# A change to a kernel

A Trainium2 kernel in Tile. Each change is traced through the code before it is run; then its result is given, and at the end why.

## The inputs

From the reference program:

~~~python
D_MODEL = 1024
BATCH = 1
SEQ = 2048
DEPTH = 1
CHUNK = 64
CONV_A_GROUPS = 8
CONV_A_GROUP_DIM = D_MODEL // 16
CONV_A_DIM = CONV_A_GROUPS * CONV_A_GROUP_DIM
CONV_A_WIDTH = 3
DN_HEADS = 4
DN_HEAD_DIM = D_MODEL // 8
DN_DIM = DN_HEADS * DN_HEAD_DIM
DN_CONV_WIDTH = 4
MIX_DIM = CONV_A_DIM + DN_DIM
IN_PROJ_DIM = 3 * CONV_A_DIM + 4 * DN_DIM + 2 * DN_HEADS
N_GROUPS = 4
EXPERTS_PER_GROUP = 8
N_EXPERTS = N_GROUPS * EXPERTS_PER_GROUP
TOP_K = 2
EXPERT_FF = D_MODEL // 2
MOE_BLOCK = 128
EPS = 1e-6
kernel_name = "hybrid_conv_deltanet_hmoe_block"
_drawn_inputs = setup_inputs
def setup_inputs(seed: int = 0) -> dict:
    key = jax.random.key(seed)
    ks = jax.random.split(key, 18)
    f32 = jnp.float32
    def normal(k, shape, scale):
        return jax.random.normal(k, shape, f32) * scale
    def gain(k, shape):
        return 1.0 + 0.05 * jax.random.normal(k, shape, f32)
    dt = jnp.exp(jax.random.uniform(ks[7], (DEPTH, DN_HEADS), f32, math.log(1e-3), math.log(1e-1)))
    return {
        "x": normal(ks[0], (BATCH, SEQ, D_MODEL), 1.0),
        "mix_norm_g": gain(ks[1], (DEPTH, D_MODEL)),
        "w_in": normal(ks[2], (DEPTH, D_MODEL, IN_PROJ_DIM), D_MODEL ** -0.5),
        "conv_a_w": normal(ks[3], (DEPTH, CONV_A_WIDTH, CONV_A_DIM), CONV_A_WIDTH ** -0.5),
        "conv_a_norm_g": gain(ks[4], (DEPTH, CONV_A_DIM)),
        "dn_conv_w": normal(ks[5], (DEPTH, DN_CONV_WIDTH, 3 * DN_DIM), DN_CONV_WIDTH ** -0.5),
        "dn_a_log": jnp.log(jax.random.uniform(ks[6], (DEPTH, DN_HEADS), f32, 1.0, 16.0)),
        "dn_dt_bias": dt + jnp.log(-jnp.expm1(-dt)),
        "dn_norm_g": gain(ks[8], (DEPTH, DN_HEAD_DIM)),
        "w_out": normal(ks[9], (DEPTH, MIX_DIM, D_MODEL), MIX_DIM ** -0.5),
        "ffn_norm_g": gain(ks[10], (DEPTH, D_MODEL)),
        "router_group_w": normal(ks[11], (DEPTH, D_MODEL, N_GROUPS), D_MODEL ** -0.5),
        "router_expert_w": normal(ks[12], (DEPTH, D_MODEL, N_EXPERTS), D_MODEL ** -0.5),
        "w_gate": normal(ks[13], (DEPTH, N_EXPERTS, D_MODEL, EXPERT_FF), D_MODEL ** -0.5),
        "w_up": normal(ks[14], (DEPTH, N_EXPERTS, D_MODEL, EXPERT_FF), D_MODEL ** -0.5),
        "w_down": normal(ks[15], (DEPTH, N_EXPERTS, EXPERT_FF, D_MODEL), EXPERT_FF ** -0.5),
        "final_norm_g": gain(ks[16], (D_MODEL,)),
    }
def setup_inputs(seed=0):
    import zlib
    import numpy as np
    out = dict(_drawn_inputs(seed))
    spreads = {}
    factors = {}
    for name, (base, spread) in spreads.items():
        noise = np.random.default_rng([zlib.crc32(name.encode()), seed]).standard_normal(out[name].shape)
        drawn = base * np.exp(spread * noise) if base else spread * noise
        out[name] = __import__('jax').numpy.asarray(drawn.astype(out[name].dtype))
    for name, factor in factors.items():
        out[name] = (out[name] * factor).astype(out[name].dtype)
    return out
~~~

## The kernel

This version passes the check below. Parts that the changes do not touch are left out, as marked.

~~~python
from contextlib import ExitStack, nullcontext
import concourse.bass as bass
import concourse.tile as tile
from concourse import mybir
from concourse.bass import ds
from concourse._compat import with_exitstack
F32 = mybir.dt.float32
F16 = mybir.dt.float16
BF16 = mybir.dt.bfloat16
I32 = mybir.dt.int32
AF = mybir.ActivationFunctionType
OP = mybir.AluOpType
AX = mybir.AxisListType.X
PSUM = bass.MemoryType.PSUM
DRAM = bass.MemoryType.DRAM
P = 128
S = 2048
D = 1024
KT = D // P
NT = S // P
NB = 4
TB = S // NB
CB = TB // P
H = 4
EPS = 1e-6
WS = 64.0
NE = 32
FF = 512
def bc(ap, shape):
    return ap.to_broadcast(shape)
@with_exitstack
def hybrid_block(ctx, tc, x, mix_g, w_in, ca_w, ca_g, dn_w, a_log, dt_bias, dn_g, w_out,
# ... lines 33 to 35 left out
    V, A, G, T = nc.vector, nc.scalar, nc.gpsimd, nc.tensor
    consts = ctx.enter_context(tc.tile_pool(name="consts", bufs=1))
    dram = ctx.enter_context(tc.tile_pool(name="dram", bufs=1, space=DRAM))
# ... lines 39 to 41 left out
    jmp = consts.tile([P, P], F32, name="jmp")
    G.iota(jmp, pattern=[[1, P]], base=0, channel_multiplier=-1, allow_small_or_imprecise_dtypes=True)
    id32 = consts.tile([P, P], F32, name="id32")
    V.tensor_scalar(id32, jmp, 0.0, None, op0=OP.is_equal)
    id16 = consts.tile([P, P], F16, name="id16")
    G.tensor_scalar(id16, jmp, 0.0, None, op0=OP.is_equal)
    eps = consts.tile([P, 1], F32, name="eps")
    V.memset(eps, EPS)
    eps2 = consts.tile([P, 1], F32, name="eps2")
    V.memset(eps2, P * EPS * EPS)
    pcol = consts.tile([P, 73], F32, name="pcol")
    gw = consts.tile([P, KT], F32, name="gw")
    ydr = dram.tile([2, KT, P, S], F16, name="ydr")
    def weave(*parts):
        live = [[b + (e - b) * 0.5 / n, (e - b) / n, g] for g, n, b, e in parts if n]
        while live:
            m = min(live, key=lambda o: o[0])
            if next(m[2], 0) == 0:
                live.remove(m)
            m[0] += m[1]
    def seq(*gs):
        for g in gs:
            yield from g
    def prio(g, n):
        while True:
            with tc.high_priority(n):
                z = next(g, 0)
            if z == 0:
                return
            yield z
    def split(hi, lo, src, scale, eng=None):
        A.activation(hi, src, AF.Copy, scale=scale)
        (eng or V).scalar_tensor_tensor(lo, src, scale, hi, op0=OP.mult, op1=OP.subtract)
    def rsqrt(dst, src, scale, add=eps):
        A.activation(dst, src, AF.Ln, bias=add, scale=scale)
        A.activation(dst, dst, AF.Exp, scale=-0.5)
    with ExitStack() as ph1:
        cp = ph1.enter_context(tc.tile_pool(name="cp", bufs=1))
        hTp = ph1.enter_context(tc.tile_pool(name="hTp", bufs=1))
        wstp = ph1.enter_context(tc.tile_pool(name="wstp", bufs=2))
        whlp = ph1.enter_context(tc.tile_pool(name="whlp", bufs=6))
        accp = ph1.enter_context(tc.tile_pool(name="accp", bufs=2, space=PSUM))
        ahalo = cp.tile([P, 2], F32, name="ahalo")
        hT = [hTp.tile([P, 2, KT, TB], F16, name=f"hT{b}") for b in range(NB)]
        w_in_v = w_in[0].rearrange("(k p) c -> p k c", p=P)
        wbs = cp.tile([P, KT, 8], F32, name="wbs")
        wba = cp.tile([P, KT, 2, 8], F16, name="wba")
        ea = cp.tile([P, H], F32, name="ea")
        def load_w(c0):
            return halve_w(fetch_w(c0))
        def fetch_w(c0):
            st = wstp.tile([P, KT, P], F32, name="wst")
            nc.sync.dma_start(st, w_in_v[:, :, c0:c0 + P])
            return st
        def halve_w(st):
            w = whlp.tile([P, 2, KT, P], F16, name="whl")
            split(w[:, 0], w[:, 1], st, WS)
            return w
        def project(w, b):
            acc = accp.tile([P, TB], F32, name="acc")
            n = 0
            for k in range(KT):
                for i, j in ((0, 0), (0, 1), (1, 0)):
                    T.matmul(acc, w[:, i, k, :], hT[b][:, j, k, :], start=(n == 0), stop=(n == 3 * KT - 1))
                    n += 1
                    if n % 4 == 0:
                        yield 1
            return acc
        def slices(g, n):
            for _ in range(n):
                if next(g, 0) == 0:
                    return
                yield 1
# ... lines 115 to 129 left out
        if True:
            one = dn.enter_context(tc.tile_pool(name="one", bufs=1))
            lng = dn.enter_context(tc.tile_pool(name="lng", bufs=2))
            two = dn.enter_context(tc.tile_pool(name="two", bufs=2))
            dp = dn.enter_context(tc.tile_pool(name="dp", bufs=3, space=PSUM))
            rp = dn.enter_context(tc.tile_pool(name="rp", bufs=2, space=PSUM))
            op = dn.enter_context(tc.tile_pool(name="op", bufs=1, space=PSUM))
            gmix = one.tile([P, D], F32, name="gmix")
            nc.scalar.dma_start(gmix, mix_g[0:1, :].to_broadcast([P, D]))
            PSPL, PPIN, GPIN = 0,0,1
            def pin(ins, on):
                if on:
                    tc.keep_in_program_order(ins)
            def load_x(b, c):
                pool, tag = ((two, "cv"), (two, "cv"), (two, "raw"), (two, "raw"))[c] if b == 0 else (wstp, "wst")
                xt = pool.tile([P, D], F32, name="xt", tag=tag)
                nc.sync.dma_start(xt, x2[b * TB + c * P:b * TB + (c + 1) * P, :])
                return xt
            def prep(b, xs=None):
                ss = two.tile([P, CB], F32, name="ss")
                for c in range(CB):
                    xt = xs[c] if xs else load_x(b, c)
                    pool, tag = (whlp, "whl") if b else (lng, "kq")
                    hh = pool.tile([P, 2, D], F16, name="hh", tag=tag)
# ... lines 154 to 159 left out
                    for i in range(2):
                        pt = dp.tile([P, KT, P], F16, name="d")
# ... lines 162 to 166 left out
            def gate_cols(b):
                pb = dp.tile([P, CB, 2, 8], F32, name="d")
# ... lines 169 to 173 left out
                t8 = two.tile([P, CB, 8], F32, name="t8")
                A.activation(t8, pb[:, :, 1, :], AF.Copy, scale=1.0 / WS)
                ba = two.tile([P, CB, 8], F32, name="ba")
                V.scalar_tensor_tensor(ba, pb[:, :, 0, :], 1.0 / WS, t8, op0=OP.mult, op1=OP.add)
                yield 1
                g = cp.tile([P, 5, CB, H], F32, name=f"gates{b}")
# ... lines 180 to 185 left out
                z = two.tile([P, 5, CB, H], F32, name="sp")
# ... lines 187 to 200 left out
                pg = dp.tile([P, CB, H], F32, name="d")
# ... lines 202 to 205 left out
                g3 = two.tile([P, 3, CB * H], BF16, name="g3")
# ... lines 207 to 212 left out
                pt = dp.tile([48, P], BF16, name="d")
                pin(T.transpose(pt, g3.rearrange("p a b -> p (a b)"), idb), b and GPIN)
                gr = cp.tile([48, P], BF16, name=f"grow{b}")
                V.tensor_copy(gr, pt)
                gates[b] = (beta, nbeta, nG, eG, gr)
            dscr = dram.tile([H, NB, 2, CB, 8, 16, 16], F32, name="dscr")
            state = {}
            rawprev = {}
            def stage1(h, b, ws, X):
                raw = two.tile([P, 3, TB + 3], F32, name="raw")
# ... lines 223 to 229 left out
                halo = two.tile([P, 3, 3], F32, name="halo")
# ... lines 231 to 233 left out
                zr = lng.tile([P, TB], F32, name="zr", bufs=3)
                A.activation(zr, acc, AF.Copy, scale=1.0 / WS)
                cv = two.tile([P, CB, 3, P], F32, name="cv")
# ... lines 237 to 239 left out
                    def tap(j):
                        return raw[:, i, j:j + TB].rearrange("p (c t) -> p c t", t=P)
# ... lines 242 to 245 left out
                sg = one.tile([P, CB, 4, P], F32, name="sg")
# ... lines 247 to 256 left out
            SVN = 8
            def stage2(h, b, X):
# ... lines 259 to 261 left out
                q2 = lng.tile([P, CB, P], F32, name="q2")
                A.activation(q2, qT, AF.Square, scale=P * EPS ** 0.5)
                pk = dp.tile([P, CB, P], F32, name="d")
                for c in range(CB):
                    T.transpose(pk[:, c], kT[:, c], id32)
                kn = two.tile([P, 6, CB], F32, name="kn")
                junk = one.tile([P, P], F32, name="junk")
# ... lines 269 to 277 left out
                pG = dp.tile([P, CB, P], F32, name="d")
# ... lines 279 to 282 left out
                eG = one.tile([P, CB, P], F32, name="eG")
                A.activation(eG, pG, AF.Exp)
                T.matmul(pG, idb, bc(mneg[:, None, :], [P, CB, P]), start=False, stop=True, skip_group_check=True)
                DT = one.tile([P, CB, P], F32, name="DT")
                for c in range(CB):
                    A.activation(DT[:, c], pG[:, c], AF.Exp, bias=kn[:, 3, c:c + 1])
                eL = lng.tile([P, CB], F32, name="eL")
                A.copy(eL, eG[:, :, P - 1])
                kq = lng.tile([P, CB, 2, P], F32, name="kq")
                G.tensor_tensor(kq, cv[:, :, 0:2], bc(eG[:, :, None, :], [P, CB, 2, P]), op=OP.mult)
                kd = lng.tile([P, CB, P], F32, name="kd")
                V.tensor_tensor(kd, pk, bc(DT[:, :, P - 1:P], [P, CB, P]), op=OP.mult)
                yield 1
                E = two.tile([P, CB, P], F32, name="E")
                it = lng.tile([P, CB, P], F32, name="it")
                for c2 in range(2):
                    pk = dp.tile([P, 2, 2, P], F32, name="d")
# ... lines 300 to 311 left out
                fs = two.tile([32, 16, 16], F32, name="fs")
                nc.sync.dma_start(fs, de.rearrange("c k j i -> (c k) j i"))
                pt = dp.tile([P, CB, P], F32, name="d")
                for c in range(CB):
                    T.transpose(pt[:, c], cv[:, c, 2, :], id32)
                vt = lng.tile([P, CB, P], F32, name="vt")
                V.tensor_tensor(vt, pt, bc(kn[:, 2, :, None], [P, CB, P]), op=OP.mult)
                yield 1
                Ts = two.tile([32, 16, 16], F32, name="Ts")
                G.tensor_copy(Ts, id16r)
                pr = one.tile([32, 256], F32, name="pr")
# ... lines 323 to 330 left out
                d2 = two.tile([P, CB, 16], F32, name="d2")
# ... lines 332 to 335 left out
            def stage3(h, b, X):
# ... lines 337 to 340 left out
                Tm = one.tile([P, CB, P], F32, name="Tm")
# ... lines 342 to 344 left out
                U = lng.tile([P, CB, P], F32, name="U")
                V.transpose(U.rearrange("p c t -> p (c t)"), Tm.rearrange("p c t -> p (c t)"))
                def part(a, q):
                    return a.rearrange("p (g q w) -> p g q w", q=2, w=16)[:, :, q]
                py = dp.tile([P, CB, P // 2], F32, name="d")
# ... lines 350 to 355 left out
                px = dp.tile([P, CB, P // 2], F32, name="d")
# ... lines 357 to 362 left out
                py = dp.tile([P, CB, 32], F32, name="d")
# ... lines 364 to 370 left out
                px = dp.tile([P, CB, 32], F32, name="d")
# ... lines 372 to 378 left out
                pt = dp.tile([h2, CB, h2], F32, name="d")
# ... lines 380 to 383 left out
                py = dp.tile([P, CB, h2], F32, name="d")
# ... lines 385 to 388 left out
                px = dp.tile([h2, CB, h2], F32, name="d")
# ... lines 390 to 393 left out
                pO = op.tile([P, CB, P], F32, name="o")
                for c in range(CB):
                    first = b == 0 and c == 0
                    xr = vt[:, c]
                    if not first:
                        St = state[h]
                        pw = rp.tile([P, P], F32, name="r")
                        T.matmul(pw, kq[:, c, 0], St, start=True, stop=True)
                        xr = two.tile([P, P], F32, name="xr")
                        V.tensor_tensor(xr, vt[:, c], pw, op=OP.subtract)
                        yield 1
                    pv = rp.tile([P, P], F32, name="r")
                    T.matmul(pv, U[:, c], xr, start=True, stop=True)
                    vn = two.tile([P, P], F32, name="vn")
                    V.tensor_scalar(vn, pv, kn[:, 4, c:c + 1], None, op0=OP.mult)
                    yield 1
                    if not (b == NB - 1 and c == CB - 1):
                        pS = rp.tile([P, P], F32, name="r")
                        T.matmul(pS, kd[:, c], vn, start=True, stop=True)
                        Sn = two.tile([P, P], F32, name="Sn")
# ... lines 414 to 422 left out
                osq = one.tile([P, TB], F32, name="osq")
# ... lines 424 to 427 left out
                pn = dp.tile([P, TB], F32, name="d")
# ... lines 429 to 433 left out
            def store_y(m, b, y, pool):
                yh = pool.tile([P, 2, TB], F16, name="yh")
                split(yh[:, 0], yh[:, 1], y, 1.0)
                for i in range(2):
                    nc.sync.dma_start(ydr[i, m, :, b * TB:(b + 1) * TB], yh[:, i])
# ... lines 439 to 443 left out
            def main1(i):
                h, b, X = units[i]
                yield from stage1(h, b, wcache[h], X)
            where = {"acs": (two, "acs"), "au": (two, "raw"), "acv": (one, "sg"), "osq": (one, "osq"), "yh": (one, "yh"),
                     "pn": (dp, "d")}
            def at(name, shape):
                pool, tag = where[name]
                kw = {"acs": {"bufs": 1}, "acs2": {"bufs": 2}}.get(tag, {})
                return pool.tile(shape, F32, name=name, tag=tag, **kw)
# ... lines 453 to 479 left out
            def load_ws(ws, cols):
                for c0 in cols:
                    ws.append(load_w(c0))
                    yield 1
            def cols_a(m):
                return [c0 + P * m for c0 in (1024, 0, 512)]
            def main2():
                for m in range(4):
                    nxt = load_ws(wcache.setdefault(H + m + 1, []), cols_a(m + 1) if m < 3 else ())
                    for b in range(NB):
                        yield from conv_a(m, b, wcache[H + m])
                        next(nxt, 0)
# ... lines 492 to 496 left out
            prow = cp.tile([73, P], F32, name="prow")
# ... lines 498 to 502 left out
            alog = cp.tile([P, H], F32, name="alog")
            nc.sync.dma_start(alog, a_log.to_broadcast([P, H]))
            dtb = cp.tile([P, H], F32, name="dtb")
            nc.sync.dma_start(dtb, dt_bias.to_broadcast([P, H]))
            nc.sync.dma_start(wbs, w_in_v[:, :, 7 * 512:7 * 512 + 8])
            acc0 = [accp.tile([P, TB], F32, name="acc") for _ in range(2)]
            p0 = prep(0, xs)
            ws = wcache[0] = []
            def tile0(c):
                cs = slice(c * P, (c + 1) * P)
                for acc, w in zip(acc0, ws[0:2]):
                    n = 0
                    for k in range(KT):
                        for i, j in ((0, 0), (0, 1), (1, 0)):
                            T.matmul(acc[:, cs], w[:, i, k, :], hT[0][:, j, k, cs], start=(n == 0),
                                     stop=(n == 3 * KT - 1))
                            n += 1
# ... lines 520 to 529 left out
            pc = dp.tile([P, 512], F32, name="d")
# ... lines 531 to 535 left out
            tri = cp.tile([P, P], F32, name="tri")
            V.tensor_scalar(tri, jmp, 0.0, None, op0=OP.is_ge)
            idb = cp.tile([P, P], BF16, name="idb")
            V.tensor_copy(idb, id32)
            mneg = cp.tile([P, P], BF16, name="mneg")
            V.tensor_scalar(mneg, jmp, 0.0, -1e30, op0=OP.is_lt, op1=OP.mult)
            omean = cp.tile([P, P], F32, name="omean")
            V.memset(omean, 1.0 / P)
            mtmp = one.tile([P, 7, P], F32, name="mtmp", tag="sg")
# ... lines 545 to 548 left out
            def blocks(k):
                V.tensor_scalar(sh[:, 0, :], pi, k, None, op0=OP.arith_shift_right)
                V.tensor_scalar(sh[:, 1, :], ji, k, None, op0=OP.arith_shift_right)
                V.tensor_copy(pf[:, 0:2, :], sh)
            lmask = []
            Yz = cp.tile([P, CB, P], F32, name="Yz")
# ... lines 555 to 559 left out
            lmask = cp.tile([P, P], F32, name="lmask")
            V.tensor_tensor(lmask, pf[:, 2, :], pf[:, 0, :], op=OP.mult)
            blocks(4)
            bd = cp.tile([P, 8], F32, name="bd")
            V.tensor_tensor(bd, pf[:, 0, 0:8], pf[:, 1, :].rearrange("p (b i) -> p b i", i=16)[:, :, 0], op=OP.is_equal)
            blocks(6)
            bones = cp.tile([P, P], F32, name="bones")
            V.tensor_tensor(bones, pf[:, 0, :], pf[:, 1, :], op=OP.is_equal)
            V.tensor_scalar(bones, bones, 1.0 / 64, None, op0=OP.mult)
            sel = cp.tile([48, 16], BF16, name="sel")
            V.tensor_tensor(sel, idb[0:48, 0:16], idb[0:48, 16:32], op=OP.add)
            V.tensor_tensor(sel, sel, idb[0:48, 32:48], op=OP.add)
            id16r = cp.tile([32, 16, 16], F32, name="id16r")
# ... lines 573 to 578 left out
            PREP = (12, 10, 10)
            GTN, GTP = 5, 1000
            PRP = 0
# ... lines 582 to 604 left out
            o1 = ctx.enter_context(tc.tile_pool(name="o1", bufs=2, side="right", reuse_waits="tile"))
            o2 = ctx.enter_context(tc.tile_pool(name="o2", bufs=2, side="right", reuse_waits="tile"))
            opj = ctx.enter_context(ExitStack())
            wop = opj.enter_context(tc.tile_pool(name="wop", bufs=1, side="right", reuse_waits="tile"))
            yp = opj.enter_context(tc.tile_pool(name="yp", bufs=2, side="right", reuse_waits="tile"))
            ap = ph1.enter_context(tc.tile_pool(name="ap", bufs=1, reuse_waits="tile"))
            app = ph1.enter_context(tc.tile_pool(name="app", bufs=2, space=PSUM, reuse_waits="tile"))
            where.update({n: (ap, n) for n in ("au", "acv", "osq", "yh")}, pn=(app, "pn"), acs=(ap, "acs2"))
            wo = wop.tile([P, 2, KT, D], F16, name="wo")
            w_out_v = w_out[0].rearrange("(k p) c -> p k c", p=P)
            def load_wo():
                for k in range(KT):
                    st = wstp.tile([P, D], F32, name="wst")
                    nc.sync.dma_start(st, w_out_v[:, k, :])
                    split(wo[:, 0, k], wo[:, 1, k], st, WS)
                    yield 1
# ... lines 621 to 625 left out
    if dbg.get("stop") == "y":
        return
    IO = bass.IndirectOffsetOnAxis
    SYNC = mybir.DependencyInfo(mybir.DependencyClass.Sync, mybir.DependencyReason.DATA)
    NSP = 3
    NST = 2
    C1 = P
    CAPS = [C1, C1, C1, 216, 188, 176, 172, 164, 160, 156, 152, 148, 148, 144, 144, 144, 140, 136, 136, 136,
            132, 132, 128, 128, 124, 124, 124, 120, 120, 120, 116, 112]
    NB2 = 2 * NE
    LAST = 3
    ACS = 4.0
    acc_d = dram.tile([S, D], F32, name="acc_d")
    h2_d = dram.tile([S, 2 * D], F16, name="h2_d")
    gt_d = dram.tile([S * NE, 1], F32, name="gt_d")
    rt = ctx.enter_context(tc.tile_pool(name="rt", bufs=1, reuse_waits="tile"))
    moe = ctx.enter_context(ExitStack())
    mw = moe.enter_context(tc.tile_pool(name="mw", bufs=2, reuse_waits="tile"))
    mst = moe.enter_context(tc.tile_pool(name="mst", bufs=5, reuse_waits="tile"))
    stages = [mst]
    psA = moe.enter_context(tc.tile_pool(name="psA", bufs=3, space=PSUM, reuse_waits="tile"))
    psT = moe.enter_context(tc.tile_pool(name="psT", bufs=2, space=PSUM, reuse_waits="tile"))
    psL = moe.enter_context(tc.tile_pool(name="psL", bufs=2, space=PSUM, reuse_waits="tile"))
    psB = moe.enter_context(tc.tile_pool(name="psB", bufs=1, space=PSUM, reuse_waits="tile"))
    W = {}
    lastw = [None]
    nstage = [0]
    def stage(pool=None):
        if pool is None:
            nstage[0] += 1
            pool = stages[nstage[0] % len(stages)]
        return pool.tile([P, D], F32, name="mst")
    def load_part(key, e, i):
        if i < 2:
            if i == 0:
                W[key, 0] = mw.tile([P, 2, KT, 2, FF], F16, name="wgu")
# ... lines 662 to 669 left out
        else:
            w = mw.tile([P, 2, FF // P, D], F16, name="wd")
# ... lines 672 to 678 left out
    def load_expert(key, e):
        for i in range(3):
            yield from load_part(key, e, i)
    OH = rt.tile([P, 2, NT, NE], F16, name="OH")
    Ms = rt.tile([P, NT + 1, NE], F16, name="Ms")
    V.memset(Ms[:, 0], 0.0)
    pos = rt.tile([P, 2, NT], F32, name="pos")
    tok = rt.tile([P, NT], F32, name="tok")
    G.iota(tok, pattern=[[P, NT]], base=-S, channel_multiplier=1, allow_small_or_imprecise_dtypes=True)
    trs = rt.tile([P, P], F16, name="trs")
    V.tensor_scalar(trs, jmp, 0.0, None, op0=OP.is_gt)
    on16 = rt.tile([P, P], F16, name="on16")
    V.memset(on16, 1.0)
    iot = rt.tile([P, max(CAPS)], F32, name="iot")
    G.iota(iot, pattern=[[1, max(CAPS)]], base=0, channel_multiplier=0, allow_small_or_imprecise_dtypes=True)
    mhalf = rt.tile([P, 4], F32, name="mhalf")
    V.memset(mhalf, -0.5)
    pcolf = rt.tile([P, 1], F32, name="pcolf")
    G.iota(pcolf, pattern=[[0, 1]], base=0, channel_multiplier=1, allow_small_or_imprecise_dtypes=True)
    caps = rt.tile([NE, NE], F32, name="caps")
    for r, c in enumerate(CAPS):
        if r == 0 or CAPS[r - 1] != c:
            G.memset(caps[:, r:], float(c))
    dn8 = rt.tile([P, 8], F32, name="dn8")
    V.tensor_scalar(dn8, iot[:, 0:8], -1.0, 16.0, op0=OP.mult, op1=OP.add)
    wrs = o1.tile([P, KT, 36], F32, name="wrs", tag="hx", bufs=1)
    nc.scalar.dma_start(wrs[:, :, 0:4], rg_w[0].rearrange("(k p) c -> p k c", p=P))
    nc.scalar.dma_start(wrs[:, :, 4:36], re_w[0].rearrange("(k p) c -> p k c", p=P))
    wr = rt.tile([P, KT, 2, 36], F16, name="wr")
    for k in range(KT):
        split(wr[:, k, 0, :], wr[:, k, 1, :], wrs[:, k], gw[:, k:k + 1])
    CM = max(CAPS)
    tabT = psB.tile([NE, CM], F32, name="tabT", tag="b")
    tabE = rt.tile([NE, CM], F16, name="tabE")
    tabG = rt.tile([P, NE, 2], I32, name="tabG")
    tabS = rt.tile([P, NE, 2], I32, name="tabS")
    gix = rt.tile([P, NE, 2], I32, name="gix")
    gfx = rt.tile([P, NE, 2], F32, name="gfx")
    selT = rt.tile([NE, NST], F16, name="selT")
    sbig = rt.tile([P, NE], F32, name="sbig")
    sidf = rt.tile([P, NSP], F32, name="sidf")
    sid = rt.tile([1, NSP], I32, name="sid")
    def latest(*es):
        es = [e.engine for e in es or (A, V)]
        found = {}
        for i in reversed(nc.cur_bb.bb.instructions):
            if i.engine in es:
                found.setdefault(i.engine, i)
                if len(found) == len(es):
                    return list(found.values())
    def first_of(oh, val, shape, n):
        V.scalar_tensor_tensor(oh, val, 0.0, bc(dn8[:, None, 0:n] if len(shape) == 3 else dn8[:, 0:n], shape),
                               op0=OP.is_ge, op1=OP.mult)
        m = o2.tile([P, CB, 1], F32, name="fm")
        V.tensor_reduce(m, oh, axis=AX, op=OP.max)
        V.tensor_tensor(oh, oh, bc(m, shape), op=OP.is_equal)
    def route(b):
        ts = slice(b * CB, (b + 1) * CB)
        sh4, sh8, sh32 = [P, CB, 4], [P, CB, 8], [P, CB, 4, 8]
        gl = o2.tile(sh4, F32, name="gl")
        m = o2.tile([P, 6, CB, 1], F32, name="rm")
        L = logits[b]
        V.tensor_reduce(m[:, 0], L[:, :, 0:4], axis=AX, op=OP.max)
        V.tensor_tensor(gl, L[:, :, 0:4], bc(m[:, 0], sh4), op=OP.subtract)
        goh = o2.tile(sh4, F32, name="goh")
# ... lines 744 to 747 left out
        el = o2.tile(sh32, F32, name="el", bufs=1)
        V.tensor_tensor(el, L[:, :, 4:36].rearrange("p t (g e) -> p t g e", g=4), bc(goh[:, :, :, None], sh32),
                        op=OP.mult)
        s8 = o2.tile([P, 3, CB, 8], F32, name="s8")
# ... lines 752 to 765 left out
        M = o2.tile([P, CB, NE], F16, name="M")
        V.tensor_tensor(M, OH[:, 0, ts], OH[:, 1, ts], op=OP.add)
        pp = psL.tile([P, CB, NE], F32, name="pl")
# ... lines 769 to 774 left out
        pq = o2.tile([P, 2, CB, NE], F16, name="pq", bufs=1)
# ... lines 776 to 778 left out
        oht = o2.tile([P, 2, CB, NE], F16, name="oht")
        V.tensor_tensor(oht, OH[:, :, ts], bc(tok[:, None, ts, None], [P, 2, CB, NE]), op=OP.mult)
        Aoh = [o2.tile([P, CB, CM], F16, name="Aoh") for _ in range(2)]
        def table(k, w):
            V.tensor_tensor(Aoh[k][:, :, w], bc(iot[:, None, w], [P, CB, w.stop - w.start]),
                            bc(pos[:, k, ts, None], [P, CB, w.stop - w.start]), op=OP.is_equal)
            for c in range(CB):
                T.matmul(tabT[:, w], oht[:, k, c], Aoh[k][:, c, w], start=(b == 0 and k == 0 and c == 0),
                         stop=(b == NB - 1 and k == 1 and c == CB - 1), skip_group_check=True)
# ... lines 788 to 791 left out
        if b == NB - 1:
            V.tensor_copy(tabE[:, 0:C1], tabT[:, 0:C1])
            p0 = psL.tile([P, NST], F32, name="pl")
# ... lines 795 to 808 left out
        gt = o2.tile([P, 2, CB, NE], F32, name="gt", bufs=1)
# ... lines 810 to 818 left out
    def pick():
        pc = psL.tile([P, NE], F32, name="pl")
        T.matmul(pc, on16, Ms[:, 2 * CB], start=True, stop=True)
        kp = o2.tile([P, NE], F32, name="kp", bufs=1)
        V.scalar_tensor_tensor(kp, pc, -float(NE), iot[:, 0:NE], op0=OP.mult, op1=OP.subtract)
        m = o2.tile([P, 1], F32, name="km")
        sel = o2.tile([P, NE], F32, name="sel", bufs=1)
        for e in range(NSP):
            V.tensor_reduce(m, kp, axis=AX, op=OP.max)
            V.tensor_scalar(sel, kp, m, None, op0=OP.is_equal)
            V.scalar_tensor_tensor(kp, sel, -1e6, kp, op0=OP.mult, op1=OP.add)
            jk = o2.tile([P, NE], F32, name="jk32", bufs=1)
# ... lines 831 to 836 left out
        V.tensor_copy(sid, sidf[0:1])
        V.tensor_tensor(selT, bc(pcolf[0:NE], [NE, NST]), sidf[0:NE, 0:NST], op=OP.is_equal)
        yield 1
    def entries(w, r, i, src, end, ids):
        V.tensor_scalar(tabS[0:w, r, i], src, float(S), None, op0=OP.add)
        V.tensor_scalar(gfx[0:w, r, i], src, float(S), float(end - 1), op0=OP.add, op1=OP.min)
        V.tensor_copy(tabG[0:w, r, i], gfx[0:w, r, i])
        V.scalar_tensor_tensor(gix[0:w, r, i], gfx[0:w, r, i], float(NE), ids, op0=OP.mult, op1=OP.add)
    tiles = {}
    logits = {}
    ybs = {}
    def load_yb(t):
        yb = yp.tile([P, 2, KT, 2 * P], F16, name="yb")
        for i in range(2):
            nc.sync.dma_start(yb[:, i], ydr[i, :, :, t * P:(t + 2) * P].rearrange("k p t -> p k t"))
        ybs[t] = ybs[t + 1] = yb
    def load_x(t):
        x1 = o1.tile([P, D], F32, name="x1")
        nc.sync.dma_start(x1, x2[t * P:(t + 1) * P, :])
        tiles[t] = [x1]
    def tile_a(t):
# ... lines 858 to 860 left out
        for n in range(2):
            po = psA.tile([P, FF], F32, name="a")
# ... lines 863 to 872 left out
            if n == 0:
                hh = o1.tile([P, 2, D], F16, name="hh")
                tiles[t].append(hh)
                ss = o2.tile([P, 2], F32, name="ss2")
# ... lines 877 to 891 left out
    def tile_b(t):
        hh = tiles.pop(t)[1]
        hx = o1.tile([P, 2, KT, P], F16, name="hx", bufs=1)
        for i in range(2):
            pt = psT.tile([P, KT, P], F16, name="t")
# ... lines 897 to 903 left out
        pl = psL.tile([P, 2, 36], F32, name="pl")
# ... lines 905 to 907 left out
        lt = o2.tile([P, 36], F32, name="lt")
        A.activation(lt, pl[:, 1], AF.Copy, scale=1.0 / WS)
        if t % CB == 0:
            logits[t // CB] = o2.tile([P, CB, 36], F32, name="L")
        V.scalar_tensor_tensor(logits[t // CB][:, t % CB], pl[:, 0], 1.0 / WS, lt, op0=OP.mult, op1=OP.add)
        yield 1
    class Job:
        def __init__(self, key, chunks):
            self.key, self.chunks = key, chunks
            self.n = sum(c[3] for c in chunks)
            self.base = None
    def gather(J, pool, tag, end=S):
        J.xr, J.gs = [], []
        for ix, gx, sx, cw in J.chunks:
            xr = pool.tile([P, 2, KT, P], F16, name="xr", tag=tag)
            G.indirect_dma_start(out=xr[0:cw].rearrange("p a k c -> p (a k c)"), out_offset=None, in_=h2_d[0:end, :],
                                      in_offset=IO(ap=ix, axis=0))
            J.xr.append(xr)
        for ix, gx, sx, cw in J.chunks:
            g = o2.tile([P, 1], F32, name="gs", bufs=6)
            G.indirect_dma_start(out=g[0:cw], out_offset=None, in_=gt_d[0:end * NE, :], in_offset=IO(ap=gx, axis=0))
            J.gs.append(g)
        yield 1
    def turn(J):
        J.xT = m2.tile([P, 2, KT, CM], F16, name="xT")
        off = 0
        for xr, (ix, gx, sx, cw) in zip(J.xr, J.chunks):
            for i in range(2):
                px = psT.tile([P, KT, P], F16, name="t")
                for k in range(KT):
                    T.transpose(px[:, k, 0:cw], xr[0:cw, i, k, :], id16[0:cw, 0:cw])
                V.tensor_copy(J.xT[:, i, :, off:off + cw], px[:, :, 0:cw])
                yield 1
            off += cw
    def gate_up(J):
        n, xT = J.n, J.xT
        J.ac = m2.tile([P, 2, FF // P, CM], F16, name="ac")
        for f in range(FF // P):
            pg = psA.tile([P, 2, 256], F32, name="a")
# ... lines 947 to 956 left out
            sl = m2.tile([P, CM], F32, name="sl")
# ... lines 958 to 960 left out
    def add(J):
        sc = []
        for yo, (ix, gx, sx, cw) in zip(J.yo, J.chunks):
            st = G.indirect_dma_start(out=acc_d, out_offset=IO(ap=sx, axis=0), in_=yo[0:cw], in_offset=None,
                                      bounds_check=S - 1, oob_is_err=False, compute_op=OP.add)
            for o in sc:
                tc.declare_no_dep(st.ins, o.ins, reason="other tokens of the same expert")
            sc.append(st)
        return sc
    sums = []
    def added(J):
        sums[:] = add(J)
        yield 1
    def down(J):
        n, ac, wd = J.n, J.ac, W[J.key, 2]
        J.yo = J.base or [o1.tile([P, D], F32, name="yo", tag="x1") for _ in J.chunks]
        if len(J.chunks) == 1:
            for q in range(2):
                py = psL.tile([P, FF], F32, name="pl")
                z = 0
                for k in range(FF // P):
                    for i, j in ((0, 0), (0, 1), (1, 0)):
# ... lines 983 to 985 left out
                        if z % 6 == 0:
                            yield 1
                yq = J.yo[0][0:n, q * FF:(q + 1) * FF]
                if J.base:
                    V.scalar_tensor_tensor(yq, py[0:n], J.gs[0][0:n], yq, op0=OP.mult, op1=OP.add)
                else:
                    A.activation(yq, py[0:n], AF.Copy, scale=J.gs[0][0:n])
        else:
            yts = []
            def back(d2):
                q = d2 // 2
                if d2 % 2 == 0:
                    J.py = [psL.tile([P, FF], F32, name="pl") for _ in J.chunks]
# ... lines 999 to 1007 left out
            for d2 in range(4):
                pg = psA.tile([P, 2, 256], F32, name="a")
# ... lines 1010 to 1018 left out
                yt = m2.tile([P, 2, CM], F32, name="yt", bufs=2)
# ... lines 1020 to 1025 left out
    RP, HT = 8, 10
    load_yb(0)
    load_x(0)
    def load_picked():
        for e in range(NST):
            yield from load_expert(e, nc.sync.value_load(sid[0:1, e:e + 1], min_val=0, max_val=NE - 1))
# ... lines 1032 to 1051 left out
    m2 = moe.enter_context(tc.tile_pool(name="m2", bufs=2, side="right", reuse_waits="tile"))
    mst2 = moe.enter_context(tc.tile_pool(name="mst2", bufs=5, side="right", reuse_waits="tile"))
    stages[:] = [mst, mst2]
    key = rt.tile([P, 4, NE], F32, name="key")
    cnt, ky, nov, oend = (key[:, i] for i in range(4))
    rank2 = rt.tile([P, 3, NE], F32, name="rank2")
    capE, eidf, last = (rank2[:, i] for i in range(3))
    bix = rt.tile([P, NT], I32, name="bix")
    eid = rt.tile([1, NE], I32, name="eid")
    ecol = rt.tile([NE, 1], F16, name="ecol")
    V.tensor_copy(ecol, pcolf[0:NE])
    ohr = rt.tile([NE, NE], F16, name="ohr")
    nblk = rt.tile([1, 1], I32, name="nblk")
    ov_d = dram.tile([P, NB2, 4], I32, name="ov_d")
    def ranks():
        pc = psL.tile([P, NE], F32, name="pl")
# ... lines 1068 to 1070 left out
        V.scalar_tensor_tensor(ky, cnt, float(NE), ky, op0=OP.mult, op1=OP.add)
        V.tensor_tensor(ky, ky, sbig, op=OP.max)
        yield 1
        sc32 = rt.tile([NE, NE], F32, name="sc32")
        rc = rt.tile([NE, 3], F32, name="rc")
# ... lines 1076 to 1078 left out
        V.scalar_tensor_tensor(sc32, ohr, 1.0, caps, op0=OP.mult, op1=OP.mult, accum_out=rc[:, 2:3])
        cc16 = rt.tile([NE, 2], F16, name="cc16")
        V.tensor_copy(cc16[:, 0:1], rc[:, 2:3])
        V.tensor_scalar(cc16[:, 1:2], rc[:, 1:2], float(NE - LAST), None, op0=OP.is_ge)
        pe = psL.tile([P, 3, NE], F32, name="pl")
# ... lines 1084 to 1089 left out
    def places():
        dyn = slice(NST, NE)
        for i, w in ((0, P), (1, CM - P)):
            pt = psL.tile([P, NE], F32, name="pl")
            T.matmul(pt[0:w], tabE[:, i * P:i * P + w], ohr, start=True, stop=True)
            entries(w, dyn, i, pt[0:w, dyn], S, eidf[0:w, dyn])
            yield 1
    def others():
        pq = o1.tile([P, 2, NT, NE], F32, name="pq2", tag="hx", bufs=1)
        V.tensor_tensor(pq, OH, bc(last[:, None, None, :], [P, 2, NT, NE]), op=OP.mult)
        yield 1
        m = o2.tile([P, 2, NT], F32, name="om", bufs=1)
        V.tensor_reduce(m, pq, axis=AX, op=OP.add)
        yield 1
        V.tensor_tensor(m[:, 0], m[:, 0], m[:, 1], op=OP.add)
        V.tensor_scalar(m[:, 0], m[:, 0], float(S), float(S), op0=OP.mult, op1=OP.add)
        V.tensor_tensor(bix, m[:, 0], tok, op=OP.add)
        yield 1
    def overflows():
        V.tensor_tensor(nov, cnt, capE, op=OP.subtract)
        V.tensor_scalar(nov, nov, 0.0, float(P - 1), op0=OP.max, op1=OP.add)
        ni = rt.tile([P, NE], I32, name="ni")
        V.tensor_copy(ni, nov)
        V.tensor_scalar(ni, ni, 7, None, op0=OP.arith_shift_right)
# ... lines 1114 to 1116 left out
        sft = rt.tile([P, NE], F32, name="sft")
# ... lines 1118 to 1122 left out
        V.tensor_tensor(nov, oend, nov, op=OP.subtract)
        yield 1
    def overflow():
        tk = o2.tile([P, 5, 2, NT], F32, name="tk", bufs=1)
        rk, cp_, tmp, hi, val = (tk[:, i] for i in range(5))
        vi = o2.tile([P, 2, NT], I32, name="vi", bufs=1)
# ... lines 1129 to 1133 left out
        V.tensor_tensor(val, pos, cp_, op=OP.is_ge)
        V.tensor_tensor(val, val, bc(tok[:, None, :], [P, 2, NT]), op=OP.mult)
        V.tensor_tensor(hi, pos, cp_, op=OP.subtract)
        V.tensor_scalar(hi, hi, 0.0, None, op0=OP.max)
        V.tensor_copy(vi, hi)
        V.tensor_scalar(vi, vi, 7, None, op0=OP.arith_shift_right)
        V.tensor_copy(tmp, vi)
        V.scalar_tensor_tensor(hi, tmp, -float(P), hi, op0=OP.mult, op1=OP.add)
        V.tensor_tensor(rk, rk, tmp, op=OP.add)
        pt = psB.tile([P, NB2], F32, name="tab2", tag="b")
        for k in range(2):
            for b in range(NB):
                ts = slice(b * CB, (b + 1) * CB)
                Ao = o2.tile([P, CB, P], F16, name="Ao", tag="Aoh")
                V.tensor_tensor(Ao, bc(iot[:, None, 0:P], [P, CB, P]), bc(hi[:, k, ts, None], [P, CB, P]),
                                op=OP.is_equal)
                Bf = o2.tile([P, CB, NB2], F16, name="Bf", tag="oht")
# ... lines 1151 to 1156 left out
        oex = o2.tile([P, NB2], F32, name="oex", bufs=1)
# ... lines 1158 to 1163 left out
        ovt = mst.tile([P, NB2, 4], I32, name="ovt", tag="mst")
        V.tensor_scalar(ovt[:, :, 0], pt, float(S), None, op0=OP.add)
        ovf = o2.tile([P, NB2], F32, name="ovf", bufs=1)
        V.tensor_scalar(ovf, pt, float(S), float(S - 1), op0=OP.add, op1=OP.min)
        V.tensor_copy(ovt[:, :, 1], ovf)
        V.scalar_tensor_tensor(ovt[:, :, 2], ovf, float(NE), oex, op0=OP.mult, op1=OP.add)
        V.tensor_copy(ovt[:, :, 3], oex)
        nc.gpsimd.dma_start(ov_d, ovt)
    GU, DN = 17, 9
    early = [Job(e, [(tabG[0:C1, e, 0:1], gix[0:C1, e, 0:1], tabS[0:C1, e, 0:1], C1)]) for e in range(NST)]
    order = []
    lo_, hi_ = NST, NE - LAST
# ... lines 1176 to 1183 left out
    for r in order:
        ch = []
        for i, cw in enumerate((min(CAPS[r], P), CAPS[r] - P)):
            if cw > 0:
                ch.append((tabG[0:cw, r, i:i + 1], gix[0:cw, r, i:i + 1], tabS[0:cw, r, i:i + 1], cw))
        jobs.append(Job(r, ch))
    def fetch(J):
        yield from gather(J, o1, "hh")
    def drain(*gs):
        for g in gs:
            for _ in g:
                pass
    AHEAD = 8
    LP, WE = 0, 0.6
    GT = 4
    NPL = NT - GT
    loads, stores, adds, outs, gathers = [], [], [], [], []
    def apart(st, others):
        for o in others:
            tc.declare_no_dep(st.ins, o.ins, reason="rows of other tokens")
    def square(x, s, n=P):
        jk = m2.tile([P, D], F16, name="jk", tag="yt")
        A.activation(jk[0:n], x, AF.Square, accum_out=s)
    def root(s):
        V.tensor_scalar(s, s, 1.0 / D, EPS, op0=OP.mult, op1=OP.add)
        G.tensor_tensor(s, s, mhalf[0:s.shape[0], 0:s.shape[1]], op=OP.pow)
    def gain(x, s, n=P, dst=None):
        V.scalar_tensor_tensor(x if dst is None else dst, x, s, gfin[0:n], op0=OP.mult, op1=OP.mult)
    xs = {}
    def load(t):
        st = G.indirect_dma_start(out=xs[t], out_offset=None, in_=acc_d, in_offset=IO(ap=bix[:, t:t + 1], axis=0),
                                  bounds_check=S - 1, oob_is_err=False)
        apart(st, adds)
        for o in sums:
            tc.add_manual_dep(st.ins, o.ins.name, SYNC, reason="the sums of the experts before")
        loads.append(st)
    def load_early():
        for t in range(AHEAD):
            xs[t] = stage()
            load(t)
            yield 1
    def load_late():
        w = mw.tile([P, NT - AHEAD, D], F32, name="xw", tag="wgu")
        with tc.issue_after(gathers[0]):
            for t in range(AHEAD, NT):
                xs[t] = w[:, t - AHEAD]
                load(t)
    def norm_all():
        for t0 in range(0, NT, GT):
            s = o2.tile([P, GT], F32, name="ss4")
# ... lines 1234 to 1237 left out
            for i in range(GT):
                t = t0 + i
                gain(xs[t], s[:, i:i + 1])
                if t < NPL:
                    st = nc.sync.dma_start(out2[t * P:(t + 1) * P, :], xs[t])
                    if t == GT:
                        tc.add_manual_dep(st.ins, adds[-1].ins.name, SYNC, reason="the scatter goes first")
                else:
                    st = G.indirect_dma_start(out=out2, out_offset=IO(ap=bix[:, t:t + 1], axis=0), in_=xs[t],
                                              in_offset=None, bounds_check=S - 1, oob_is_err=False)
                    apart(st, outs + stores)
                    stores.append(st)
                yield 1
    def rows_of(ix, cw, xf):
        gathers[:] = [G.indirect_dma_start(out=xf[0:cw], out_offset=None, in_=acc_d, in_offset=IO(ap=ix, axis=0)).ins]
        return xf[0:cw]
    def norm_rows(x, dst=None):
        n = x.shape[0]
        s = o2.tile([P, 1], F32, name="ss1", bufs=4)[0:n]
        square(x, s, n)
        root(s)
        gain(x, s, n, dst)
    def store_rows(x, sx, more=True):
        st = G.indirect_dma_start(out=out2, out_offset=IO(ap=sx, axis=0), in_=x, in_offset=None,
                                  bounds_check=S - 1, oob_is_err=False)
        if more:
            apart(st, stores)
            outs.append(st)
    def finish(J):
        if J.base:
            ix, gx, sx, cw = J.chunks[0]
            st = G.indirect_dma_start(out=acc_d, out_offset=IO(ap=sx, axis=0), in_=J.base[0][0:cw], in_offset=None,
                                      bounds_check=S - 1, oob_is_err=False)
        else:
            st = add(J)[0]
        apart(st, loads)
        adds.append(st)
        yield 1
    def behind(g, ins):
        while True:
            with ExitStack() as held:
                for i in ins:
                    held.enter_context(tc.issue_after(i))
                z = next(g, 0)
            if z == 0:
                return
            yield z
    eids = {}
    def part(j, i):
        if j < NST or j >= len(jobs):
            return
        r = jobs[j].key
        if i == 0:
            src = sid if r < NSP else eid
            with tc.issue_after(lastw[0]):
                eids[r] = nc.sync.value_load(src[0:1, r:r + 1], min_val=0, max_val=NE - 1)
        dp_ = LP if j == len(jobs) - 1 else 0
        tc.cur_priority += dp_
# ... lines 1296 to 1300 left out
    PT, PG, PW = 200, 200, 0
# ... lines 1302 to 1307 left out
    LAG, LA, LB = (1,), 0.05, 0.5
    late, marks = [], []
    for j, J in enumerate(jobs):
# ... lines 1311 to 1326 left out
        if left == LAST:
            gfin = o1.tile([P, D], F32, name="gfin", tag="hx", bufs=1)
# ... lines 1329 to 1332 left out
        elif left == 1:
            J.base = [rows_of(J.chunks[0][0], J.n, stage())]
            ends = [(rows_of(L.chunks[0][0], L.n, o1.tile([P, D], F32, name="end", tag="hh")), L.chunks[0][2])
                    for L in jobs[-LAST:-1]]
# ... lines 1337 to 1355 left out
    end = stage()[0:J.n]
    def rest():
        for x, sx in ends:
            norm_rows(x)
        yield from slices(na, 2 * GT)
        norm_rows(J.base[0][0:J.n], end)
        yield from slices(na, 2 * GT)
        for x, sx in ends + [(end, J.chunks[0][2])]:
            store_rows(x, sx)
    drain(behind(rest(), marks[-1]))
    nb_ = nc.values_load(nblk[0:1, 0:1], min_val=0, max_val=NB2)
    with tc.For_i(0, nb_, 1) as i:
        overflow()
        ox = o2.tile([P, 4], I32, name="ox")
        nc.sync.dma_start(ox, ov_d[:, ds(i, 1), :].rearrange("p b q -> p (b q)"))
        e = nc.sync.value_load(ox[0:1, 3:4], min_val=0, max_val=NE - 1)
        J = Job("o", [(ox[:, 1:2], ox[:, 2:3], ox[:, 0:1], P)])
        drain(fetch(J), load_expert("o", e), turn(J), gate_up(J), down(J))
        add(J)
        x = rows_of(ox[:, 1:2], P, stage())
        norm_rows(x)
        store_rows(x, ox[:, 0:1], False)
_INS = ['x', 'mix_norm_g', 'w_in', 'conv_a_w', 'conv_a_norm_g', 'dn_conv_w', 'dn_a_log', 'dn_dt_bias', 'dn_norm_g',
        'w_out', 'ffn_norm_g', 'router_group_w', 'router_expert_w', 'w_gate', 'w_up', 'w_down', 'final_norm_g']
def kernel(**inputs):
# ... lines 1381 to 1387 left out
    for name in _INS:
        a = _np.ascontiguousarray(inputs[name])
        arrays[f"in_{name}_dram"] = a
        args.append(nc.dram_tensor(f"in_{name}_dram", a.shape, _mybir.dt.from_np(a.dtype), kind="ExternalInput").ap())
    args.append(nc.dram_tensor("out_0_dram", (1, S, D), F32, kind="ExternalOutput").ap())
# ... lines 1393 to 1397 left out
~~~

## The check

Each version is built for the chip and then run in the instruction-level simulator with its race detector on. The run must end, and the outputs must be finite and agree with the reference within bounds. A version can fail by a data race, a semaphore race, a deadlock, NaN or inf, wrong values, a read of memory that it has not written, or a refusal by the build. The simulator fills memory that was never written with NaN and refuses most reads of bytes that still belong to an earlier tile. Tile gives a tile its slot at its first write; tiles of one tag take their slots in the order in which the code first writes them, while other ready work may be reordered; a deadlock over slots is found when the kernel is built.

## Change 1, to the kernel above

~~~diff
--- before.py
+++ after.py
@@ -630,8 +630,8 @@
     NSP = 3
     NST = 2
     C1 = P
-    CAPS = [C1, C1, C1, 216, 188, 176, 172, 164, 160, 156, 152, 148, 148, 144, 144, 144, 140, 136, 136, 136,
-            132, 132, 128, 128, 124, 124, 124, 120, 120, 120, 116, 112]
+    CAPS = [C1, C1, C1, 224, 192, 176, 176, 168, 160, 160, 152, 152, 152, 144, 144, 144, 144, 136, 136, 136,
+            136, 136, 128, 128, 128, 128, 128, 128, 128, 128, 128, 112]
     NB2 = 2 * NE
     LAST = 3
     ACS = 4.0
@@ -916,14 +916,18 @@
             self.key, self.chunks = key, chunks
             self.n = sum(c[3] for c in chunks)
             self.base = None
+    def even(n):
+        return -(-n // 16) * 16
     def gather(J, pool, tag, end=S):
         J.xr, J.gs = [], []
         for ix, gx, sx, cw in J.chunks:
+            cw = even(cw)
             xr = pool.tile([P, 2, KT, P], F16, name="xr", tag=tag)
             G.indirect_dma_start(out=xr[0:cw].rearrange("p a k c -> p (a k c)"), out_offset=None, in_=h2_d[0:end, :],
                                       in_offset=IO(ap=ix, axis=0))
             J.xr.append(xr)
         for ix, gx, sx, cw in J.chunks:
+            cw = even(cw)
             g = o2.tile([P, 1], F32, name="gs", bufs=6)
             G.indirect_dma_start(out=g[0:cw], out_offset=None, in_=gt_d[0:end * NE, :], in_offset=IO(ap=gx, axis=0))
             J.gs.append(g)
@@ -1185,7 +1189,7 @@
         ch = []
         for i, cw in enumerate((min(CAPS[r], P), CAPS[r] - P)):
             if cw > 0:
-                ch.append((tabG[0:cw, r, i:i + 1], gix[0:cw, r, i:i + 1], tabS[0:cw, r, i:i + 1], cw))
+                ch.append((tabG[0:even(cw), r, i:i + 1], gix[0:even(cw), r, i:i + 1], tabS[0:cw, r, i:i + 1], cw))
         jobs.append(Job(r, ch))
     def fetch(J):
         yield from gather(J, o1, "hh")
~~~

### Trace

1. Hunks in order.
 - `CAPS`: 32 new values (20 on the first line, 12 on the second). `max(CAPS)` goes 216 → 224, so `CM`, `iot`, `tabT`, `tabE`, `Aoh`, `xT`, `ac`, `sl`, `yt` widen, and the `caps` memsets change.
 - `even(n)` rounds up to 16. `gather` uses it for the rows of `xr` and `gs`.
 - Job chunks: `tabG` and `gix` slices become `0:even(cw)`; `tabS` and the stored `cw` keep the true width.

2. Which ranks have two chunks? Before, values above 128 sat at ranks 3 to 21 (216 … 132). Now 224 … 136 sit at ranks 3 to 21 as well; ranks 22 to 30 are 128 and rank 31 is 112. The sets are equal, so `if cw > 0` makes the same jobs with the same chunk counts, and slot order over `hh` and `gs` is unchanged.

3. Do the lengths of `ix` and `xr` agree? Rank 3: second chunk 96, `even` 96. Rank 7: 168 − 128 = 40 → 48, index slice `tabG[0:48, 7, 1:2]`, destination `xr[0:48]`. Rank 21: 8 → 16 on both sides. Rank 31: 112 → 112. The `early` jobs and the overflow job carry 128, which `even` leaves at 128. All lengths match.

4. Are the extra index rows written? `places` runs `(1, CM - P)` with w = 96, and `entries` writes `tabG[0:w, r, i]` and `gix[0:w, r, i]` for every rank of `dyn`. The largest rounded second chunk is 96. Every rounded slice lies within the 96 rows, and all ranks from `NST` on are in `dyn`; nothing unwritten is read.

5. Could an extra row gather out of bounds? `gfx` is clamped by `float(end - 1), op1=OP.min`, with `end` = S in `places`. An empty entry gives 2047, a filled one a real token. `gix` is 32·token + expert, below `end * NE`. These rows exist in `h2_d` and `gt_d`.

6. Do the surplus rows reach a result? `turn` transposes `xr[0:cw, i, k, :]` with the stored `cw` and advances `off += cw`; `add` writes `yo[0:cw]` through `tabS[0:cw]`. At rank 7, rows 40 to 47 of `xr` and `gs` are dropped on the printed lines; the inner lines of `down` are left out. Widths 8, 16, 24, … are even, so 2-byte transposes fill whole words, as the Trainium skill's PSUM page asks.

7. `rows_of` takes `J.chunks[0][0]` with destination `xf[0:cw]`, so a rounded index would be longer than the destination. For single-chunk jobs the widths are 128 or 112, multiples of 16; the lengths stay equal. The construction of `order` is partly left out, but all chunk-0 widths are such multiples.

8. Is each token still counted once? `caps` comes from `CAPS` by memset at each change; `capE` is used in `nov = cnt - capE` and overflow uses `pos` against the capacity. Values up to 224 are exact in fp16 `cc16`. Tokens past the capacity go to overflow, while `tabS` stops at the same `cw`. The split is consistent.

9. PSUM: `tabT` is 224·4 = 896 bytes, within a 2 KiB bank; `pg` is `[P, 2, 256]` and holds n = 224. Both fit.

10. SBUF space in the expert phase, printed tiles, bytes per partition: consts 1696, `rt` about 9472, `o1` 20480, `o2` about 12288, `mw` 98304, `mst` and `mst2` 40960, `m2` 14336 + 7168 + 1792 + 4096 = 27392 (`yt` keeps its slot because `jk` needs 2048). The sum is about 210592 of about 212,800 (about 208 KiB). The growth is xT 512, ac 256, Aoh 128, sl 64, iot 32: 992 bytes. It fits by about 2,200; tiles in left-out lines are unknown, so this closes only for the printed ones.

11. Ordering: the gathers write a wider part of the same tiles and read wider parts of `tabG`/`gix`; Tile tracks these accesses. The `declare_no_dep` pairs in `add` concern scatters, whose `tabS` slices hold distinct tokens of one expert; those in `apart` are declared for rows of other tokens. No new unordered pair arises.

12. Forecast: the riskiest new access is the gather through `tabG[0:even(cw), r, 1:2]`, closed by `places` with w = 96 and the `end - 1` clamp. Remaining doubt is nearly 1 KiB more SBUF in a tight layout. A pass is expected.

Verdict before the run: it passes the check (chance of passing: 86 in 100).

### Result

The version passed the check. It also gave the right result on a Trainium2 chip.

## Why change 1 passed

A near version read memory that it had not written, or went out of bounds:

~~~text
RuntimeError: Attempt to read data for sbuf tensor yo_13285 (id: 1163) accessed memory that's potentially conflicting with
  - yo_12804 (line 986, id: 1133)
~~~

From that version to this one (the hunks that bear on the fault; 6 others are left out):

~~~diff
--- before.py
+++ after.py
@@ -972,5 +966,5 @@
         sc = []
         for yo, (ix, gx, sx, cw) in zip(J.yo, J.chunks):
-            st = G.indirect_dma_start(out=acc_d, out_offset=IO(ap=sx, axis=0), in_=yo[0:even(cw)], in_offset=None,
+            st = G.indirect_dma_start(out=acc_d, out_offset=IO(ap=sx, axis=0), in_=yo[0:cw], in_offset=None,
                                       bounds_check=S - 1, oob_is_err=False, compute_op=OP.add)
             for o in sc:
@@ -1196,5 +1190,5 @@
         for i, cw in enumerate((min(CAPS[r], P), CAPS[r] - P)):
             if cw > 0:
-                ch.append((tabG[0:even(cw), r, i:i + 1], gix[0:even(cw), r, i:i + 1], tabS[0:even(cw), r, i:i + 1], cw))
+                ch.append((tabG[0:even(cw), r, i:i + 1], gix[0:even(cw), r, i:i + 1], tabS[0:cw, r, i:i + 1], cw))
         jobs.append(Job(r, ch))
     def fetch(J):
~~~

`even` rounds only what is gathered. `gather` fills `xr[0:cw]` and `g[0:cw]` with its local rounded `cw`, while the job keeps the true width. Nine ranks really round: rank 7 (40 to 48), ranks 10 to 12 (24 to 32) and ranks 17 to 21 (8 to 16). The surplus indices are written, because `places` runs with w = `CM - P` = 96, and `float(end - 1)` keeps them in bounds.

The easiest break lies at the output. `yo` shares tag `x1`, so rows that `down` does not write still belong to the slot's earlier tile. The printed single-chunk branch writes only `J.yo[0][0:n]`; the two-chunk writes are left out. `in_=yo[0:cw]` with `tabS[0:cw, ...]` reads no further than the true width.

The near version scattered `yo[0:even(cw)]` through `tabS[0:even(cw), ...]`, so wherever the rounding adds rows it read rows of `yo` past the true width. Its `CAPS` are not printed. The message fits this: a read of `yo_13285` conflicting with `yo_12804`. Which rank it was is not named. The message concerns the source rows; where the surplus targets pointed is not printed.

The deciding rule, refusal of bytes that still belong to an earlier tile, is the checker's, seen in the message. The near version on a chip: not run.

The trace in hindsight. The forecast was right. Step 6 decided it: `add` writes `yo[0:cw]` through `tabS[0:cw]`, so the surplus gathered rows end in `xr` and `gs`. Steps 3 to 5 closed the index side with w = 96 and the clamp.

Recounted: 96 rows in the second block, 896 bytes for `tabT`, 992 bytes of growth, and 210592 of about 212,800 bytes, leaving about 2,200.

Step 6 rested partly on left-out lines of `down`, step 7 on left-out lines of `order`, and step 10 on unseen tiles. The pass settles that the space suffices and that the left-out lines made no read of an unwritten row that the simulator refuses, in the run made.

To carry over. When a gather is rounded up to more rows than the computation fills, check that the scatter's source and index slices keep the true width, because the output tile's extra rows still belong to the slot's earlier tile.
